# A change to a kernel

A Trainium2 kernel in raw Bass. Each change is traced through the code before it is run; then its result is given, and at the end why.

## The inputs

From the reference program:

~~~python
D_MODEL = 1024
BATCH = 1
SEQ = 512
DEPTH = 1
F32 = jnp.float32
CHUNK = 64
N_BRANCH = 4
BRANCH_WIDTH = D_MODEL
EPS = 1e-6
SSM_HEAD_DIM = 64
SSM_HEADS = BRANCH_WIDTH // SSM_HEAD_DIM
SSM_GROUPS = 4
SSM_STATE = 128
SSM_CONV = 4
SSM_XBC = BRANCH_WIDTH + 2 * SSM_GROUPS * SSM_STATE
LRU_BLOCKS = 16
LRU_BLOCK = BRANCH_WIDTH // LRU_BLOCKS
LRU_CONV = 4
LRU_C = 8.0
RET_HEADS = 8
RET_QK_DIM = 64
RET_V_DIM = BRANCH_WIDTH // RET_HEADS
RET_QK = RET_HEADS * RET_QK_DIM
ROPE_BASE = 10000.0
RWKV_HEAD = 64
RWKV_HEADS = BRANCH_WIDTH // RWKV_HEAD
RWKV_W_LORA = 64
RWKV_A_LORA = 64
RWKV_G_LORA = 128
RWKV_IN = 3 * BRANCH_WIDTH + RWKV_W_LORA + RWKV_A_LORA + RWKV_G_LORA
RWKV_LN_EPS = 64e-5
D_FF = 256 * ((8 * D_MODEL // 3 + 255) // 256)
FFN_CONV = 3
IN_SPLITS = (BRANCH_WIDTH, SSM_XBC, SSM_HEADS,
             BRANCH_WIDTH, BRANCH_WIDTH,
             RET_QK, RET_QK, BRANCH_WIDTH, BRANCH_WIDTH,
             RWKV_IN,
             N_BRANCH * D_MODEL)
def setup_inputs(seed=0):
    out = dict(first_inputs(seed))
    for name, value in second_inputs(seed + 1).items():
        if name != "x":
            out[name + "_2"] = value
    return out
def setup_inputs(seed=0):
    import zlib
    import numpy as np
    out = dict(_drawn_inputs(seed))
    spreads = {}
    factors = {'c_2': 8.0,
     'ctx_2': 8.0,
     'c_ctx_2': 8.0,
     'w_mod_2': 8.0,
     'b_mod_2': 8.0,
     'norm_mix_2': 8.0,
     'norm_ffn_2': 8.0,
     'w_in_2': 8.0,
     'conv_qkv_2': 8.0,
     'a_log_2': 8.0,
     'dt_bias_2': 8.0,
     'gdn_norm_2': 8.0,
     'na_rpb_2': 8.0,
     'w_out_2': 8.0,
     'w_router_2': 8.0,
     'w_gate_2': 8.0,
     'w_up_2': 8.0,
     'w_down_2': 8.0}
    for name, (base, spread) in spreads.items():
        noise = np.random.default_rng([zlib.crc32(name.encode()), seed]).standard_normal(out[name].shape)
        drawn = base * np.exp(spread * noise) if base else spread * noise
        out[name] = __import__('jax').numpy.asarray(drawn.astype(out[name].dtype))
    for name, factor in factors.items():
        out[name] = (out[name] * factor).astype(out[name].dtype)
    return out
~~~

## The kernel

This version passes the check below. Parts that the changes do not touch are left out, as marked.

~~~python
from contextlib import ExitStack
import numpy as np
import concourse.bass as bass
from concourse import mybir
F32 = mybir.dt.float32
ALU = mybir.AluOpType
ACT = mybir.ActivationFunctionType
AX = mybir.AxisListType
P = 128
D = 1024
KT = D // P
T = 512
# ... lines 13 to 41 left out
CONSTS = [("ident", 128), ("ones", 128), ("eps", 1), ("causal", 128), ("headsum", 128), ("fold", 16), ("iota", 128),
# ... lines 43 to 54 left out
def consts():
# ... lines 56 to 59 left out
    put("ident", np.eye(P))
# ... lines 61 to 96 left out
    both = lambda m: np.concatenate([m[:64, :64], m[:64, :64]], axis=0).astype(np.float32)
# ... lines 98 to 126 left out
class Core:
    def __init__(self, nc, ctx, dram):
        self.nc, self.ctx, self.dram = nc, ctx, dram
        self.phases = None
        self.arena = self.sb("arena", PLANES * T)
        self.params = self.sb("params", NCOLS)
        self.cst = self.sb("cst", NCONST)
        self.small = self.sb("small", 256)
        self.mods = self.sb("mods", 160)
        self.ps = ctx.enter_context(nc.psum_tensor("ps", [P, 8, 512], F32))
        self.loaded = [self.sem(f"loaded{i}") for i in range(RING)]
        self.piece_done = self.sem("piece_done")
        self.pieces = 0
        self.ahead = 0
        self.plan, self.planned = [], 0
        self.act_evac = self.sem("act_evac")
        self.dve_evac = self.sem("dve_evac")
        self.conv_done = self.sem("conv_done")
        self.post_done = self.sem("post_done")
        self.n_act = self.n_dve = self.n_conv = self.n_post = 0
        self.st_mul, self.st_cop, self.st_sumd, self.st_sump, self.st_asm, self.st_t = (
            self.sem(f"halves_{x}") for x in ("product", "copied", "sum_dve", "sum_pool", "assembled", "turned"))
        self.n_mul = self.n_cop = self.n_sumd = self.n_sump = self.n_asm = self.n_t = 0
        self.dve_chain = Chain(self.sem("dve_chain"))
        self.act_chain = Chain(self.sem("act_chain"))
# ... lines 152 to 157 stand in the diff
    def sb(self, name, n):
        return self.ctx.enter_context(self.nc.sbuf_tensor(name, [P, n], F32))
    def sem(self, name):
        s = (self.phases or self.ctx).enter_context(self.nc.semaphore(name))
        if self.phases:
            self.used.append(s)
        return s
    def retire(self):
        self.old = self.phases, self.used
        self.phases, self.used = self.ctx.enter_context(ExitStack()), []
    def clear_retired(self, pool):
        for s in self.old[1]:
            pool.sem_clear(s)
    def reuse_retired(self):
        self.old[0].close()
    def pl(self, i, n=1):
        return self.arena[:, i * T:(i + n) * T]
    def col(self, name, i=0, n=1):
        a = COL_AT[name] + i
        return self.params[:, a:a + n]
    def const(self, name, n=None):
        a = CONST_AT[name]
# ... lines 180 to 185 stand in the diff
        @block.sync
        def _(sp):
            for dst, src in moves:
                sp.dma_start(dst, src).then_inc(done, 16)
            sp.wait_ge(done, 16 * len(moves))
def plan(k, step, *args, ring=False, **more):
    k.plan.append((step, args, more, ring))
def run_plan(k):
    for n, (step, args, more, _) in enumerate(k.plan):
        if step is project_phase or step is down_phase or step is experts_phase or step is rwkv_core_phase or "fills" in more:
            following = []
            for later, a, extra, ring in k.plan[n + 1:]:
                if ring:
                    break
                if later is project_phase:
                    following = [p[0] for j in a[1] for p in j["pieces"]][:RING]
                    break
                if later is down_phase:
                    following = down_pieces(a[1])[:RING]
                    break
                if "fills" in extra:
                    following = [f[0] for f in extra["fills"]][:RING]
                    break
                if later is experts_phase:
# ... lines 210 to 229 left out
        for i, (src, _, _) in enumerate(self.fills):
# ... lines 231 to 241 left out
        for _ in range(min(count, KT * len(self.fills) - self.step)):
# ... lines 243 to 262 left out
def project_phase(k, jobs, following=(), beside=None, moves=(), ahead=None, side=None, halves=None, afterwards=None, tail=None, loads=None):
# ... lines 264 to 298 left out
    with nc.Block() as block:
        @block.sync
        def _(sp):
            if ahead is not None:
                ahead.sync(sp)
            for i, (src, _, kn) in enumerate(pieces):
                g = piece0 + i
                if i == RING:
                    if ahead is not None:
                        ahead.sync_later(sp)
                    for dst, other in moves:
                        sp.dma_start(dst, other).then_inc(moved, 16)
                if i < k.ahead:
                    continue
                if g >= RING:
                    sp.wait_ge(k.piece_done, g - RING + 1)
                sp.dma_start(slot(g)[:, :src.shape[-1]], src).then_inc(k.loaded[g % RING], 16)
            if len(pieces) <= RING:
                for dst, other in moves:
                    sp.dma_start(dst, other).then_inc(moved, 16)
            if loads is not None:
                loads(sp)
            load_following(k, sp, following)
            if moves:
                sp.wait_ge(moved, 16 * len(moves))
        if beside is not None:
# ... lines 325 to 330 stand in the diff
            for i, j in enumerate(jobs):
                if side is not None:
                    side.pe(pe, i)
                if i >= BANKS:
                    pe.wait_ge(*evac[i - BANKS])
                out = k.bank(i % BANKS)
                kt = sum(p[2] for p in j["pieces"])
                for src, ka, kn in j["pieces"]:
                    pe.wait_ge(k.loaded[g % RING], 16 * (g // RING + 1))
                    w = slot(g)
                    m = src.shape[-1] // kn
                    if j.get("swap"):
                        for t in range(j["n"] // P):
                            for q in range(kn):
                                if ahead is not None and i == 0 and t == 0:
                                    pe.wait_ge(*ahead.ready_at(ka + q))
                                last = nc.tensor.matmul(out[:, t * m:(t + 1) * m], j["rhs"](ka + q)[:, t * P:(t + 1) * P],
                                                        w[:, q * m:(q + 1) * m], start=(q == 0), stop=(q == kn - 1))
                    else:
                        for n in range(kn):
                            q = (n + 4) % 8 if isinstance(ahead, HeadNorm) and kn == KT else n
                            if ahead is not None and i == 0:
                                if q == 0 and isinstance(ahead, HeadNorm):
                                    ahead.pe_spread(pe)
# ... lines 355 to 456 left out
def down_phase(k, jobs, planes, turned, sums, copies, following=(), beside=None, tail=None):
# ... lines 458 to 493 left out
        return v[:, :, n * HT:(n + 1) * HT]
    def t(p, n):
        if n == "T1":
            return x(p, 0, 1)
        return k.pl(turned[n][p], 2)[:, 0:counts[p] * HT].rearrange("p (q t) -> p q t", t=HT)
    def half(u, n):
        i = PRODUCTS.index(n)
        bank, h = (6, u % 2) if n == "P4" else (3 * (u % 2) + i // 2, i % 2)
        return k.bank(bank)[:, h * HT:(h + 1) * HT]
    def opens(n):
        return PRODUCTS.index(n) % 2 == 0
    evac = lambda c: (k.dve_evac, d0 + c + 1)
    USED_BY = {"S1": "P5", "S3": "P7", "S2": "P6", "S4": "P3"}
    with nc.Block() as block:
        @block.sync
        def _(sp):
            for i, src in enumerate(pieces):
                g = piece0 + i
                if i < k.ahead:
                    continue
                if g >= RING:
                    sp.wait_ge(k.piece_done, g - RING + 1)
                sp.dma_start(slot(g)[:, :src.shape[-1]], src).then_inc(k.loaded[g % RING], 16)
            load_following(k, sp, following)
        if beside is not None:
# ... lines 519 to 524 stand in the diff
                    ins = nc.tensor.matmul(half(u, n), lhs[:, q * P:(q + 1) * P], rhs[:, q, :], start=(p == 0 and q == 0 and opens(n)),
                                           stop=(p == NP - 1 and q == counts[p] - 1), skip_group_check=True)
                ins.then_inc(k.piece_done if n in FREES else made, 1)
            for s in range(STEPS):
                u, p = divmod(s, NP)
                if p == 0 and u >= 2:
                    pe.wait_ge(*evac(2 * u - 3))
                weights_in(pe, s, 0)
                products(s, "P1", part(s, 0, 0), x(p, 0, 0))
                products(s, "P2", part(s, 0, 1), x(p, 1, 0))
                pe.wait_ge(*sum_in(s, "S1"))
                pe.wait_ge(*turn_in(p, "T1"))
                products(s, "P5", plane(s, "S1"), t(p, "T1"))
                pe.wait_ge(*sum_in(s, "S3"))
                products(s, "P7", plane(s, "S3"), t(p, "T3"))
                pe.wait_ge(*sum_in(s, "S2"))
                pe.wait_ge(*turn_in(p, "T2"))
                products(s, "P6", plane(s, "S2"), t(p, "T2"))
                pe.wait_ge(*sum_in(s, "S4"))
                products(s, "P3", plane(s, "S4"), x(p, 1, 1))
                pe.wait_ge(*turn_in(p, "T4"))
                if p == 0 and u >= 1:
                    pe.wait_ge(*evac(2 * u - 1))
                weights_in(pe, s, 1)
                products(s, "P4", part(s, 1, 1), t(p, "T4"))
# ... lines 550 to 650 left out
def fast_phase(k, jobs, h, following=(), beside=None, moves=(), ahead=None, afterwards=None, tail=None, side=None):
# ... lines 652 to 689 left out
    for u in h.units:
        if u[0] == "S":
            _, i, n = u
            at = [free.pop(0) for _ in range(4)]
# ... lines 694 to 697 left out
        else:
            _, i = u
            at = free.pop(0)
# ... lines 701 to 728 left out
        before = splits[u["s"] - 1] if u["s"] else None
# ... lines 730 to 753 left out
    with nc.Block() as block:
# ... lines 755 to 762 left out
                        ahead.sync_later(sp)
                    for dst, other in moves:
                        sp.dma_start(dst, other).then_inc(moved, 16)
                if i < k.ahead:
                    continue
                if g >= RING:
                    sp.wait_ge(k.piece_done, g - RING + 1)
                sp.dma_start(slot(g)[:, :src.shape[-1]], src).then_inc(k.loaded[g % RING], 16)
            if len(pieces) <= RING:
                for dst, other in moves:
                    sp.dma_start(dst, other).then_inc(moved, 16)
            load_following(k, sp, following)
            if moves:
                sp.wait_ge(moved, 16 * len(moves))
        @block.gpsimd
        def _(pool):
            if beside is not None:
                beside(pool)
            if h.pool:
                if opening:
                    pool.wait_ge(*summed(splits[0], "S4"))
                for u in splits[opening:]:
                    sum_op(pool, nc.gpsimd, u, "S1", k.st_sump)
                    sum_op(pool, nc.gpsimd, u, "S3", k.st_sump)
            if afterwards is not None:
# ... lines 788 to 793 stand in the diff
                    last = nc.tensor.matmul(k.bank(b)[:, 0:HT], lhs[:, q * P:(q + 1) * P], rhs[:, q, :], start=(first and q == 0), stop=(q == 3),
                                            skip_group_check=True)
                return last
            def bank_free(at):
                if at[1] is not None:
                    pe.wait_ge(*at[1])
            if ahead is not None:
                ahead.pe(pe)
            added = 0
            for ui, u in enumerate(units):
                i = u["i"]
                for n, (at, source, _) in enumerate(h.folds):
                    if at == ui:
                        pe.wait_ge(*jobs[source]["evac"])
                        if isinstance(ahead, FirstNorm):
                            pe.wait_ge(k.rest_in, 16)
                        if n >= 1:
                            pe.wait_ge(k.fold_out, n)
                        for t in range(jobs[source]["n"] // P):
                            ins = nc.tensor.matmul(k.bank(6)[:, 16 * t:16 * t + 16], jobs[source]["dst"][:, t * P:(t + 1) * P], k.const("fold"),
                                                   start=True, stop=True)
                        ins.then_inc(k.folded, 1)
                if tail is not None and ui >= 2:
                    while added < units[ui - 1]["i"]:
                        tail.add(pe, added)
# ... lines 819 to 1110 left out
    def __init__(self, k, src, dst, weight, scratch, bank=7, n=T, shift=None, early=False, squares=KT):
# ... lines 1112 to 1134 left out
        nc.scalar.activation(self.inv, self.sums, ACT.Ln, scale=1.0 / D, bias=self.k.const("eps")).then_inc(self.inverse, 1)
# ... lines 1136 to 1281 left out
        nc.scalar.activation(self.inv, self.sums, ACT.Ln, scale=1.0 / D, bias=self.k.const("eps")).then_inc(self.inverse, 1)
# ... lines 1283 to 1294 left out
class TwoNorms:
# ... lines 1296 to 1311 left out
    def pe(self, pe):
# ... lines 1313 to 1316 left out
        for t in range(4):
            ins = k.nc.tensor.transpose(k.bank(6)[:, t * P:(t + 1) * P], self.turned[:, t * P:(t + 1) * P], k.const("ident"))
# ... lines 1319 to 1368 left out
def mamba_phase(k, z, xs, bt, ct, w, fills=(), following=()):
# ... lines 1370 to 1398 left out
    with nc.Block() as block:
# ... lines 1400 to 1406 left out
        def _(act):
            nc.scalar.activation(nega, k.col("ssm_a_log", 0, 16), ACT.Exp).then_inc(neg_in, 1)
            act.wait_ge(e_ready, 1)
            nc.scalar.activation(sp_[1], sp_[0], ACT.Exp).then_inc(e_done, 1)
            fill.evict(act, 0, ACT.Copy)
            evicted = 1
            def product_copied(g):
                act.wait_ge(cb_ok, g + 1)
                if g >= 2:
                    act.wait_ge(mult_ok, 4 * (g - 1))
                nc.scalar.activation(cb(g)[:, 0:512], k.bank(0), ACT.Copy)
                nc.scalar.activation(cb(g)[:, 512:896], k.bank(1)[:, 0:384], ACT.Copy)
                nc.scalar.activation(cb(g)[:, 896:1280], k.bank(2)[:, 0:384], ACT.Copy).then_inc(cb_copied, 1)
            product_copied(0)
            for c in range(8):
                for h in (2 * c, 2 * c + 1):
                    act.wait_ge(sub_ok, TT * (h + 1))
                    for i in range(TT):
                        e = ee(h)[:, OFF[i]:OFF[i] + T - P * i]
                        ins = nc.scalar.activation(e, e, ACT.Exp, bias=colr[:, i, h:h + 1])
                    ins.then_inc(exp_ok, 1)
                if c % 2 == 1 and c < 7:
                    product_copied((c + 1) // 2)
                while evicted < len(fills) and KT * (evicted + 1) <= LEAD + EARLY + sum(share[:c]):
                    fill.evict(act, evicted, ACT.Copy)
                    evicted += 1
            for i in range(evicted, len(fills)):
# ... lines 1434 to 1439 stand in the diff
                for i in range(TT):
                    ins = nc.tensor.matmul(cb_out[i], k.pl(bt + g)[:, i * P:(i + 1) * P], k.pl(ct + g)[:, i * P:T], start=True, stop=True)
                ins.then_inc(cb_ok, 1)
            fill.products(pe, LEAD)
            pe.wait_ge(dta_ok, 1)
            for i in range(TT):
                ins = nc.tensor.transpose(k.bank(6)[0:48, i * P:(i + 1) * P], dta[:, i, :], k.const("ident"))
            ins.then_inc(dta_t, 1)
            products_of(0)
            fill.products(pe, EARLY)
            pe.wait_ge(rel_ok, 1)
            for i in range(TT):
                ins = nc.tensor.transpose(k.bank(5)[:, 16 * i:16 * i + 16], rel[0:16, OFF[i]:OFF[i] + P], k.const("ident")[0:16, 0:16])
            ins.then_inc(small_t, 1)
            pe.wait_ge(cb_copied, 1)
            for n in range(8):
                i, part = n // 2, n % 2
                if n >= 2:
                    pe.wait_ge(xdt_ok, n - 1)
                for c in range(4):
                    ins = nc.tensor.transpose(k.bank(n % 2)[:, c * P:(c + 1) * P], k.pl(xs + 4 * part + c)[:, i * P:(i + 1) * P], k.const("ident"))
                ins.then_inc(xs_t, 1)
            pe.wait_ge(xdt_ok, 8)
            for c in range(9):
# ... lines 1464 to 1525 left out
                        for i in range(TT):
                            d = cb(c // 2)[:, OFF[i]:OFF[i] + P]
                            nc.vector.tensor_tensor(d, d, k.const("causal"), ALU.mult).then_inc(masked, 1)
                if c >= 2:
                    u = c - 2
                    dve.wait_ge(y_ok, u + 1)
                    nc.vector.scalar_tensor_tensor(out=k.pl(y0 + u), in0=k.pl(xs + u), scalar=k.col("ssm_d", u), in1=ybank(u), op0=ALU.mult, op1=ALU.add).then_inc(y_out, 1)
                if c < 8:
                    for h in (2 * c, 2 * c + 1):
                        dve.wait_ge(masked, TT * (h // 4 + 1))
                        dve.wait_ge(exp_ok, h + 1)
                        nc.vector.tensor_tensor(ee(h), ee(h), cb(h // 4), ALU.mult).then_inc(mult_ok, 1)
    k.ahead = len(following)
    return y0
def lru_phase(k, gate, xc, r, i, th, fills=(), following=()):
    nc = k.nc
    pl = k.pl
    p8, m8, s0, s1, s2 = (k.small[:, 8 * n:8 * n + 8] for n in range(5))
    e_ready, e_done, p_ok = k.sem("l_e_ready"), k.sem("l_e_done"), k.sem("l_p_ok")
    a_ok, q_ok, s_ok = k.sem("l_a_ok"), k.sem("l_q_ok"), k.sem("l_s_ok")
    x_ok, h_ok = k.sem("l_x_ok"), k.sem("l_h_ok")
    fill = Fill(k, fills, range(8), "l")
    with nc.Block() as block:
        @block.sync
        def _(sp):
# ... lines 1551 to 1556 stand in the diff
            for c in range(8):
                nc.gpsimd.tensor_tensor(pl(i + c), pl(i + c), pl(xc + c), ALU.mult).then_inc(x_ok, 1)
            for c in range(8):
                pool.wait_ge(h_ok, c + 1)
                k.pool_chain(pool, nc.gpsimd.tensor_tensor(pl(gate + c), pl(gate + c), pl(xc + c), ALU.mult))
        @block.scalar
        def _(act):
            act.wait_ge(e_ready, 1)
            nc.scalar.activation(s1, s0, ACT.Exp).then_inc(e_done, 1)
            act.wait_ge(p_ok, 1)
            for c in range(8):
                nc.scalar.activation(pl(th + c), pl(r + c), ACT.Tanh, scale=p8[:, c:c + 1]).then_inc(a_ok, 1)
                nc.scalar.activation(pl(r + c), pl(r + c), ACT.Exp, scale=m8[:, c:c + 1]).then_inc(a_ok, 1)
            for c in range(8):
                act.wait_ge(q_ok, c + 1)
                nc.scalar.activation(pl(th + c), pl(th + c), ACT.Sqrt).then_inc(s_ok, 1)
            for i in range(len(fills)):
                fill.evict(act, i, ACT.Sigmoid)
        @block.vector
        def _(dve):
            link = lambda ins: k.dve_chain(dve, ins)
            link(nc.vector.tensor_scalar(p8, k.col("lru_lam", 0, 8), -1.0, None, ALU.mult))
            softplus_steps(k, dve, None, p8, s0, s1, s2, e_done, e_ready, 0)
            link(nc.vector.tensor_scalar(m8, p8, -8.0, None, ALU.mult))
            nc.vector.tensor_scalar(p8, p8, 8.0, None, ALU.mult).then_inc(p_ok, 1)
# ... lines 1582 to 1605 left out
    def act(self, act, i):
        pass
    def dve(self, dve, i):
        k, nc, n = self.k, self.k.nc, i - self.FIRST
        link = lambda ins: k.dve_chain(dve, ins)
        if 0 <= n < 8:
            x = self.planes[n]
            dve.wait_ge(self.turned, n + 1)
            link(nc.vector.tensor_tensor(self.tmp, k.bank(6 + n % 2), self.sin, ALU.mult))
            link(nc.vector.tensor_tensor(x, x, self.cos, ALU.mult))
            nc.vector.tensor_tensor(x, x, self.tmp, ALU.add).then_inc(self.rotated, 1)
            dve.wait_ge(self.rotated, n + 1)
def ret_phase(k, q, kk, v, g, y, table, w):
    nc = k.nc
    pl = k.pl
    s_ok, d_ok, y_ok, sq_ok, y_out, var_ok, log_ok, root_ok, out_ok = (
        k.sem(f"r_{x}") for x in ("s_ok", "d_ok", "y_ok", "sq_ok", "y_out", "var_ok", "log_ok", "root_ok", "out_ok"))
    tab = pl(table, 8).rearrange("p (h l) -> p h l", l=T)
    vt = pl(v, 8).rearrange("p (i c) -> p i c", c=D)
    ee = lambda h: pl(w, 5)[:, (h % 2) * TRI:(h % 2) * TRI + TRI]
    sq = lambda u: pl(w + 5 + u % 2)
    rt = lambda u: pl(w + 7 + u % 2)
    bank = lambda u: k.bank(6 + u % 2)
    TWOS = 4
# ... lines 1630 to 1635 stand in the diff
                for i in range(TT):
                    for e in range(2):
                        rows = slice(64 * e, 64 * e + 64)
                        ins = nc.tensor.matmul(tri_bank(k, e, i), pl(kk + m)[rows, i * P:(i + 1) * P], pl(q + m)[rows, i * P:T], start=True, stop=True)
                ins.then_inc(s_ok, 1)
            def values(u):
                pe.wait_ge(d_ok, u + 1)
                if u >= 2:
                    pe.wait_ge(log_ok, u - 1)
                for i in range(TT):
                    ins = nc.tensor.matmul(bank(u)[:, i * P:T], vt[:, i, u * P:(u + 1) * P],
                                           ee(u)[:, OFF[i]:OFF[i] + T - P * i], start=(i == 0), stop=(i == 3))
                ins.then_inc(y_ok, 1)
            def squares(u):
                pe.wait_ge(sq_ok, u + 1)
                pe.wait_ge(y_out, u + 1)
                nc.tensor.matmul(bank(u), k.const("ones"), sq(u), start=True, stop=True).then_inc(var_ok, 1)
            scores(0)
            for m in range(TWOS):
                values(2 * m)
                if m + 1 < TWOS:
                    scores(m + 1)
                values(2 * m + 1)
                squares(2 * m)
# ... lines 1660 to 1704 left out
def rwkv_core_phase(k, r, kk, v, sg, a, norm, lora, hs, w, gated, gate_w, merged, last=(), following=()):
# ... lines 1706 to 1717 left out
    S = lambda n: ST[:, (n % 4) * P:(n % 4 + 1) * P]
# ... lines 1719 to 1728 left out
    strict, incl, ident = k.const("strictC"), k.const("inclC"), k.const("identC")
# ... lines 1730 to 1732 left out
    before = lambda p: k.small[:, EC - 1 + 8 * p:EC + 7 + 8 * p].rearrange("p (i q) -> p i q", q=2)
# ... lines 1734 to 1772 left out
        return (sum(share[:n]), sum(share[:n + 1])) if 0 <= n < len(share) else (0, 0)
    a_made_at = lambda p, s: p * len(A) + A.index(s) + 1
    b_made_at = lambda p, s: p * len(B) + B.index(s) + 1
    def users_before(s):
        n = B.index(s)
        found = [[t for t in range(n) if b in B_BANKS[t]] for b in B_BANKS[n]]
        return [B[f[-1]] if f else None for f in found]
    a_steps = lambda beat: A[beat * len(A) // 16:(beat + 1) * len(A) // 16]
    b_steps = lambda beat, turns: [s for s, t in zip(B, B_BEAT) if t == beat and s.startswith("tr") == turns]
    BLOCKS = PAIRS + 4
    with nc.Block() as block:
        @block.sync
        def _(sp):
            sp.dma_start(pl(gate_w, 2), k.dram["lora_g"]).then_inc(gw_in, 16)
            sp.wait_ge(b_made, PAIRS * len(B))
            for n, (src, _) in enumerate(last):
                sp.dma_start(slot(n), src).then_inc(gate_in[n], 16)
            sp.wait_ge(o_ok, PAIRS)
            for c in range(KT):
                sp.dma_start(pl(MRG_PL + c), merged[c]).then_inc(merged_in, 16)
            sp.wait_ge(u_ok, 7 * PAIRS)
            sp.wait_ge(turned, PAIRS - 1)
            sp.wait_ge(bonus_in, PAIRS - 1)
            sp.wait_ge(pool_ok, 6 * PAIRS)
            load_following(k, sp, following)
# ... lines 1798 to 1803 stand in the diff
                        t = chunk(i, q)
                        ins = nc.tensor.matmul(k.bank(b + h)[half(q), 64 * i:64 * i + 64], l[half(h), t], r[half(h), t], start=True, stop=True)
                return ins
            def cells(l, r, b, r_cell=cell):
                for h in range(2):
                    for i in range(TT):
                        for q in range(2):
                            ins = nc.tensor.matmul(k.bank(b)[half(q), cell(h, i)], l[half(q), cell(h, i)], r[half(q), r_cell(h, i)], start=True, stop=True)
                return ins
            def blocks64(l, r, b):
                for h in range(2):
                    for i in range(TT):
                        for q in range(2):
                            other = k.const("ident")[half(q), half(q)] if r is None else r[half(q), cell(h, i)]
                            ins = nc.tensor.matmul(k.bank(b)[half(q), cell(h, i)], l[half(q), cell(h, i)], other, start=True, stop=True)
                return ins
            def turn(src, b, by):
                for i in range(TT):
                    t = slice(i * P, (i + 1) * P)
                    if by is None:
                        ins = nc.tensor.transpose(k.bank(b)[:, t], src[:, t], k.const("ident"))
                    else:
                        ins = nc.tensor.matmul(k.bank(b)[:, t], src[:, t], by, start=True, stop=True)
                return ins
# ... lines 1828 to 2162 left out
        def _(dve):
# ... lines 2164 to 2190 left out
            def step_lt(p):
# ... lines 2192 to 2197 left out
                nc.vector.tensor_tensor(eight(XT(p)), eight(XT(p)), mask8(ident), ALU.add).then_inc(lt_out, 1)
# ... lines 2199 to 2307 left out
def attention_phase(k, q, kt, vt, v, kc, vc, y, w, w2):
    nc = k.nc
    pl = k.pl
    NK = 2 * P + CTX
    heads = [(2 * hp + e, i) for hp in range(4) for i in range(TT) for e in range(2)]
    UNITS = len(heads) // 2
    B = lambda m: pl(w + m % 4)
    Sx = lambda m: pl(w + 4 + m % 6)
    PT = lambda m: pl(w2 + m % 4)
    top = lambda m: k.small[:, 2 * (m % 6):2 * (m % 6) + 1]
    total = lambda m: k.small[:, 2 * (m % 6) + 1:2 * (m % 6) + 2]
    scored = lambda m: k.bank(m % 4)
    turned = lambda m: k.bank(4 + m % 2)
    out = lambda n: k.bank(6 + n % 2)[:, 0:P]
    b_in = [k.sem(f"a_b_in{i}") for i in range(4)]
    s_ok, s_used, max_ok, e_ok, r_ok, p_ok, t_ok, t_out, y_ok, y_out, b_zero = (
        k.sem(f"a_{s}") for s in ("s_ok", "s_used", "max_ok", "e_ok", "r_ok", "p_ok", "t_ok", "t_out", "y_ok", "y_out", "b_zero"))
    v_ok, v_out, p_dve = k.sem("a_v_ok"), k.sem("a_v_out"), k.sem("a_p_dve")
    by_dve = lambda m: m == 1 or m % 4 == 3
    shared = lambda m: ((p_dve if by_dve(m) else p_ok), sum(by_dve(t) == by_dve(m) for t in range(m + 1)))
    with nc.Block() as block:
        @block.sync
        def _(sp):
            for m, (h, i) in enumerate(heads):
                if m >= 4:
                    sp.wait_ge(s_used, m - 3)
# ... lines 2334 to 2339 stand in the diff
                hp, i = heads[2 * n][0] // 2, heads[2 * n][1]
                lhs = lambda e: pl(q + hp)[64 * e:64 * e + 64, i * P:(i + 1) * P]
                a, b = key_tiles(i)
                near = pl(kt + hp).rearrange("p (t c) -> p t c", c=P)[:, a:b + 1:b - a, :]
                for e in range(2):
                    nc.tensor.matmul(scored(2 * n + e)[:, 0:2 * P], lhs(e), near[64 * e:64 * e + 64, :, :], start=True, stop=True)
                for e in range(2):
                    ins = nc.tensor.matmul(scored(2 * n + e)[:, 2 * P:NK], lhs(e), kc[64 * e:64 * e + 64, hp, :], start=True, stop=True)
                ins.then_inc(s_ok, 1)
            def turn(m):
                pe.wait_ge(*shared(m))
                if m < 2:
                    pe.wait_ge(v_out, m + 1)
                else:
                    pe.wait_ge(t_out, m - 1)
                for j in range(4):
                    ins = nc.tensor.transpose(turned(m)[:, j * P:(j + 1) * P], Sx(m)[:, j * P:(j + 1) * P], k.const("ident"))
                ins.then_inc(t_ok, 1)
            def values(n):
                hp, i = heads[2 * n][0] // 2, heads[2 * n][1]
                pe.wait_ge(t_out, 2 * n + 2)
                if n < 2:
                    pe.wait_ge(v_out, TT)
                else:
                    pe.wait_ge(y_out, n - 1)
# ... lines 2365 to 2372 left out
            for t in range(TT):
                for c in range(4):
                    ins = nc.tensor.transpose(k.bank(4 + t)[:, c * P:(c + 1) * P], pl(vt + c)[:, t * P:(t + 1) * P], k.const("ident"))
# ... lines 2376 to 2449 left out
class GdnColumns:
# ... lines 2451 to 2477 left out
    def pe_rows(self, pe):
        nc, k = self.k.nc, self.k
        pe.wait_ge(self.g_ok, 1)
        nc.tensor.matmul(k.bank(6)[0:48, 0:P], self.g, k.const("ident"), start=True, stop=True)
        nc.tensor.matmul(k.bank(6)[0:48, P:2 * P], self.g, k.const("flip"), start=True, stop=True).then_inc(self.rows_in, 1)
    def pe_columns(self, pe):
        nc, k = self.k.nc, self.k
        pe.wait_ge(self.rows_ok, 1)
        for n in range(2):
            ins = nc.tensor.transpose(k.bank(7)[:, 48 * n:48 * n + 48], self.rows[:, n * P:(n + 1) * P], k.const("ident")[0:48, 0:48])
# ... lines 2488 to 2498 left out
    def dve(self, dve):
# ... lines 2500 to 2509 left out
        for n, t in enumerate((63, 127, 0, 64)):
            link(nc.vector.tensor_scalar(ends[:, n * P:(n + 1) * P], k.const("ones"), k.const("ident")[:, t:t + 1], None, ALU.mult))
# ... lines 2512 to 2522 left out
        before = sums16.rearrange("p (q b) -> p q b", b=4)[:, :, 0:3].unsqueeze(3).broadcast_to([48, 4, 3, 16])
# ... lines 2524 to 2681 left out
def gdn_phase(k, q, kv, ctx_kv, cp, y, planes, late, fills):
# ... lines 2683 to 2695 left out
    S = lambda n, d: S_[2 * (n % 2) + d]
# ... lines 2697 to 2715 left out
    ident, identC = k.const("ident"), k.const("identC")
    incl = lambda g: k.const(("inclC", "inclTC")[direction(g)])
    after = lambda g: k.const(("strictTC", "strictC")[direction(g)])
# ... lines 2719 to 2721 left out
    both = lambda b: k.ps[:, b[0]:b[1] + 1, 0:256]
# ... lines 2723 to 2768 left out
        n = ORDER.index((s, g))
        mine = s in ON_DVE
        return (m_dve if mine else m_act), sum((t[0] in ON_DVE) == mine for t in ORDER[:n + 1])
    a_made_at = lambda s, g: 12 * g + A.index(s) + 1
    def a_out(s, g):
        return (a_act, 4 * g + int(s[1:])) if s[0] == "Y" else (a_dve, 8 * g + 2 * int(s[-1]) - (s[1] == "T"))
    a_steps = lambda beat: A[beat * len(A) // BEATS:(beat + 1) * len(A) // BEATS]
    lats_before = lambda g: max(g - 2, 0)
    chunk = lambda b, beat: (b - 4) // 2 if b >= 4 and b % 2 == 0 and (b - 4) // 2 < 3 else None
    chunk_out = lambda n: 2 * (n - 4)
    fill_in, fill_made, fill_out = (k.sem(f"g_fill_{x}") for x in ("in", "made", "out"))
    FILL_AT = {(7, beat): 1 for beat in range(0, 16, 2)}
    FILL_AT.update({(8, beat): 2 for beat in range(0, 16, 2)})
    fill_planes = A_SET[0] + [F]
    fills_before = lambda b, beat: sum(n for at, n in FILL_AT.items() if at < (b, beat))
    fills_ended = lambda b, beat: range(fills_before(b, beat) // 4, (fills_before(b, beat) + FILL_AT.get((b, beat), 0)) // 4)
    with nc.Block() as block:
        @block.sync
        def _(sp):
            sp.wait_ge(xv_ok, 2 * 4 + 2)
            sp.wait_ge(lm_ok, 5 * 4 + 5)
            sp.wait_ge(m_made, made_at("XT5", 4))
            sp.wait_ge(*out_at("QK", 5))
            for n, (src, _, _) in enumerate(fills):
# ... lines 2793 to 2798 stand in the diff
                        other = ident[rows(z), rows(z)] if r is None else r[rows(z), cell(t)]
                        ins = nc.tensor.matmul(k.bank(b)[rows(z), cell(t)], l[rows(z), cell(t)], other, start=True, stop=True)
                return ins
            def to_tiles(b, l, r):
                for h in range(4):
                    for z, ti in ((0, 0), (1, 1), (0, 1), (1, 0)):
                        c = cell(4 * ti + h)
                        left = ident[rows(z), rows(z)] if l is None else l[rows(z), c]
                        ins = nc.tensor.matmul(k.bank(b[z])[rows(ti), cell(h)], left, r[rows(z), c], start=True, stop=True)
                return ins
            def to_chunks(b, l, r):
                for h in range(4):
                    for ti, z in ((0, 0), (1, 1), (0, 1), (1, 0)):
                        c = turned_cell(z, h)
                        ins = nc.tensor.matmul(k.bank(b[ti])[rows(z), cell(h)], l[rows(ti), c], r[rows(ti), c], start=True, stop=True)
                return ins
            def in_tiles(b, l, r):
                for z in range(2):
                    for h in range(4):
                        for ti in range(2):
                            c = turned_cell(z, h)
                            ins = nc.tensor.matmul(k.bank(b)[rows(ti), c], l[rows(ti), c], r[rows(ti), c], start=True, stop=True)
                return ins
            def step_a(s, g):
# ... lines 2823 to 2846 left out
            def step_m(s, g):
# ... lines 2848 to 2873 left out
                elif s[:2] in ("kt", "vt"):
                    o = token(g, int(s[2]), 0)
                    for h in range(4):
                        src = (key if s[0] == "k" else value)(g, h)[:, o:o + P]
                        ins = nc.tensor.transpose(k.bank(b)[:, wide(h)], src, ident)
# ... lines 2879 to 3044 left out
        def _(pool):
# ... lines 3046 to 3059 left out
            for b in range(BLOCKS):
                for beat in range(BEATS):
# ... lines 3062 to 3094 left out
                    if 2 <= b < GROUPS + 2:
                        g = b - 2
                        e = 2 * lats_before(g)
                        if lat(g) and beat in (9, 13):
# ... lines 3099 to 3103 left out
                            tt(heads(DIAGE), ident.unsqueeze(1).broadcast_to([P, 4, P]), by_head(C_EGC, g, ti)).then_inc(diage_ok, 1)
# ... lines 3105 to 3218 left out
def route_phase(k, norm, router, logits, lg, work, msk, slot_t, ht, x, loads):
# ... lines 3220 to 3232 left out
    with nc.Block() as block:
# ... lines 3234 to 3248 left out
            link(nc.vector.reciprocal(sm, sm))
            nc.vector.tensor_tensor(lg, lg, bc(sm), ALU.mult).then_inc(a_ok, 1)
            dve.wait_ge(t_ok, 1)
            left = k.bank(0)[0:E, :]
            for _ in range(rounds):
                link(nc.vector.max(m8, left))
                link(nc.vector.match_replace(W, m8, left, -1.0))
                left = W
            link(nc.vector.tensor_scalar(M, W, -1.0, None, ALU.is_equal))
            link(nc.vector.tensor_tensor_scan(W, ones, M, 0.0, ALU.mult, ALU.add))
            nc.vector.tensor_tensor(W, W, M, ALU.mult).then_inc(s_ok, 1)
            dve.wait_ge(back, 1)
            link(nc.vector.tensor_copy(slot_t, k.bank(1)[:, 0:TT * E].rearrange("p (i e) -> p i e", e=E)))
        @block.scalar
        def _(act):
            norm.act(act)
            act.wait_ge(c_ok, 1)
            nc.scalar.activation(columns, k.bank(3)[:, 0:16 * TT].rearrange("p (i m) -> p i m", m=16)[:, :, 0], ACT.Copy).then_inc(c_out, 1)
            act.wait_ge(sub_ok, 1)
            nc.scalar.activation(lg, lg, ACT.Exp).then_inc(e_ok, 1)
            act.wait_ge(c_out, 1)
            for n in range(8):
                act.wait_ge(h_ok, n + 1)
                nc.scalar.activation(htv[:, n // 2, (n % 2) * 512:(n % 2) * 512 + 512], k.bank(4 + n % 4), ACT.Copy,
# ... lines 3273 to 3278 stand in the diff
            for i in range(TT):
                ins = nc.tensor.matmul(k.bank(3)[:, 16 * i:16 * i + 16], norm.rt[:, i * P:(i + 1) * P], k.const("ident")[:, 0:16], start=True, stop=True)
            ins.then_inc(c_ok, 1)
            pe.wait_ge(m_ok, 1)
            for i in range(TT):
                ins = nc.tensor.matmul(k.bank(2)[:, i * E:(i + 1) * E], logits[:, i * P:(i + 1) * P], k.const("fold"), start=False, stop=True,
                                       skip_group_check=True)
            ins.then_inc(l_ok, 1)
            pe.wait_ge(a_ok, 1)
            for i in range(TT):
                ins = nc.tensor.transpose(k.bank(0)[0:E, i * P:(i + 1) * P], lg[:, i, :], k.const("ident"))
            ins.then_inc(t_ok, 1)
            for n in range(8):
                if n >= 4:
                    pe.wait_ge(h_out, n - 3)
                for c in range(4):
                    ins = nc.tensor.transpose(k.bank(4 + n % 4)[:, c * P:(c + 1) * P], k.pl(x + 4 * (n % 2) + c)[:, (n // 2) * P:(n // 2 + 1) * P], k.const("ident"))
                ins.then_inc(h_ok, 1)
            pe.wait_ge(s_ok, 1)
            for i in range(TT):
                ins = nc.tensor.transpose(k.bank(1)[:, i * E:(i + 1) * E], W[:, i * P:(i + 1) * P], k.const("ident")[0:E, 0:E])
            ins.then_inc(back, 1)
def expert_order():
    order = []
# ... lines 3303 to 3319 left out
def experts_phase(k, lg, slot_t, ht, sel, selg, xe, hid, hid_t, ye, gt, x, scale, late, norm, out, gain, shift, following=()):
# ... lines 3321 to 3346 left out
    wide = lambda n: P * len(groups[n])
    parts = [2 * len(pairs) for pairs in groups]
    parts_to = [sum(parts[:n + 1]) for n in range(len(groups))]
    XE = lambda n: pl(xe, 4)[:, 0:KT * wide(n)].rearrange("p (c s) -> p c s", s=wide(n))
    G = lambda p: pl(gt + p % 2)
    gather_bank = lambda n: 0 if n else 6
    sum_bank = lambda u, c: (4, 5, 0, 1)[c % 4] if u == PAIRS - 1 else 4 + c % 2
    htv = pl(ht, 8).rearrange("p (i c) -> p i c", i=TT)
    SEL = lambda n: pl(sel, 2)[:, 0:TT * wide(n)].rearrange("p (i s) -> p i s", i=TT)
    SELG = pl(selg)
    iota = lambda ne: k.const("iota")[:, 1:65].unsqueeze(1).unsqueeze(1).broadcast_to([P, TT, ne, 64])
    of_experts = lambda t, e, ne: t[:, :, e:e + ne].unsqueeze(3).broadcast_to([P, TT, ne, 64])
    with nc.Block() as block:
        @block.sync
        def _(sp):
            for i, (m, e, q) in enumerate(order):
                g = base + i
                if i < k.ahead or RING <= i < EARLY:
                    continue
                if i >= SLOTS:
                    sp.wait_ge(k.piece_done, g - SLOTS + 1)
                sp.dma_start(slot(g), expert_source(k, m, e, q)).then_inc(loaded(g)[0], 16)
            for c in range(KT):
                sp.wait_ge(*norm.ready_at(c))
                sp.dma_start(out[c * P:(c + 1) * P, :], norm.dst(c)).then_inc(k.out_done, 16)
# ... lines 3372 to 3377 stand in the diff
                    pe.wait_ge(sel_ok, n + 1)
                per = 512 // wide(n)
                for i in range(TT):
                    ins = nc.tensor.matmul(k.bank(gather_bank(n) + c // per)[:, (c % per) * wide(n):(c % per + 1) * wide(n)], htv[:, i, c * P:(c + 1) * P],
                                           SEL(n)[:, i, :], start=(i == 0), stop=(i == TT - 1))
                if c % per == per - 1:
                    ins.then_inc(x_ok, 1)
            def gates(p):
                pe.wait_ge(gate_ok, p + 1)
                if p >= 2:
                    pe.wait_ge(sc_out, 8 * (p - 1))
                for i in range(TT):
                    ins = nc.tensor.transpose(k.bank(4)[:, i * P:(i + 1) * P], SELG[:, i * P:(i + 1) * P], k.const("ident"))
                ins.then_inc(g_ok, 1)
            def turn(u):
                pe.wait_ge(hid_ok, u + 1)
                if u >= 1:
                    pe.wait_ge(y_out, u)
                for f in range(8):
                    ins = nc.tensor.transpose(k.bank(6 + f // 4)[:, (f % 4) * P:(f % 4 + 1) * P], H[:, f * P:(f + 1) * P], k.const("ident"))
                ins.then_inc(t_ok, 1)
            def scatter(u, c):
                if c == 0:
                    pe.wait_ge(y_out, u + 1)
                    pe.wait_ge(g_out, min(u + 2, PAIRS))
# ... lines 3403 to 3844 left out
~~~

## The check

Each version is built for the chip and then run in the instruction-level simulator with its race detector on. The run must end, and the outputs must be finite and agree with the reference within bounds. A version can fail by a data race, a semaphore race, a deadlock, NaN or inf, wrong values, a read of memory that it has not written, or a refusal by the build. The simulator fills memory that was never written with NaN and refuses most reads of bytes that still belong to an earlier tile.

## Change 1, to the kernel above

~~~diff
--- before.py
+++ after.py
@@ -152,6 +152,7 @@
         self.pool_chain = Chain(self.sem("pool_chain"))
         self.rms = [self.sem(f"rms_{s}") for s in ("squared", "summed", "inverse", "root", "ready")]
         self.n_rms = 0
+        self.spare_products = [0, 2, 3, 2, 2, 0, 0, 7, 2, 10, 0, 9, 0, 7, 7, 12, 0, 0, 3, 3, 0, 2]
         self.out_done = self.sem("out_done")
         self.spread_in = [self.sem(f"spread_in{n}") for n in range(4)]
         self.phases, self.used = self.ctx.enter_context(ExitStack()), []
@@ -180,6 +181,9 @@
         return self.cst[:, a:a + (n or dict(CONSTS)[name])]
     def bank(self, b):
         return self.ps[:, b, :]
+    def keep_busy(self):
+        for _ in range(self.spare_products.pop(0)):
+            self.nc.tensor.matmul(self.bank(0)[:, 0:P], self.const("ident"), self.const("ident"), start=True, stop=True)
 def load_phase(k, moves, done=None):
     done = done or k.sem(f"moved{k.nc.next_id()}")
     with k.nc.Block() as block:
@@ -325,6 +329,7 @@
             block.gpsimd(beside)
         @block.tensor
         def _(pe):
+            k.keep_busy()
             g = piece0
             if ahead is not None:
                 ahead.pe(pe)
@@ -519,6 +524,7 @@
             block.gpsimd(beside)
         @block.tensor
         def _(pe):
+            k.keep_busy()
             def products(s, n, lhs, rhs):
                 u, p = divmod(s, NP)
                 for q in range(counts[p]):
@@ -788,6 +794,7 @@
                 afterwards(pool)
         @block.tensor
         def _(pe):
+            k.keep_busy()
             def halved(u, n, lhs, rhs, first=True):
                 b = u["banks"][n][0]
                 for q in range(4):
@@ -1434,6 +1441,7 @@
                 fill.evict(act, i, ACT.Copy)
         @block.tensor
         def _(pe):
+            k.keep_busy()
             def products_of(g):
                 if g >= 1:
                     pe.wait_ge(cb_copied, g)
@@ -1551,6 +1559,7 @@
             fill.sync(sp, following)
         @block.tensor
         def _(pe):
+            k.keep_busy()
             fill.products(pe, KT * len(fills))
         @block.gpsimd
         def _(pool):
@@ -1630,6 +1639,7 @@
     with nc.Block() as block:
         @block.tensor
         def _(pe):
+            k.keep_busy()
             def scores(m):
                 if m >= 1:
                     pe.wait_ge(d_ok, 2 * m)
@@ -1798,6 +1808,7 @@
             sp.wait_ge(merged_in, 16 * KT)
         @block.tensor
         def _(pe):
+            k.keep_busy()
             def products(l, r, b):
                 for i in range(TT):
                     for h, q in ((0, 0), (1, 1), (1, 0), (0, 1)):
@@ -2334,6 +2345,7 @@
                 sp.dma_start(B(m)[:, 0:2 * P], k.dram["rpb"][h, i]).then_inc(b_in[m % 4], 16)
         @block.tensor
         def _(pe):
+            k.keep_busy()
             def scores(n):
                 if n >= 2:
                     pe.wait_ge(s_used, 2 * n - 2)
@@ -2793,6 +2805,7 @@
                 sp.dma_start(fill_planes[n], src).then_inc(fill_in, 16)
         @block.tensor
         def _(pe):
+            k.keep_busy()
             def cells(b, l, r):
                 for t in range(8):
                     for z in range(2):
@@ -3273,6 +3286,7 @@
                                      scale=columns[:, n // 2:n // 2 + 1]).then_inc(h_out, 1)
         @block.tensor
         def _(pe):
+            k.keep_busy()
             pe.wait_ge(router.offset_ok, 1)
             nc.tensor.matmul(by_token, k.const("ones"), router.offset.unsqueeze(1).broadcast_to([P, TT, E]), start=True, stop=False, skip_group_check=True)
             pe.wait_ge(norm.root, norm.base + 1)
@@ -3372,6 +3386,7 @@
             sp.wait_ge(k.out_done, 16 * KT)
         @block.tensor
         def _(pe):
+            k.keep_busy()
             g = base
             def gather(n, c):
                 if c == 0:
~~~

### Trace

1. The hunks, in order.
- `Core.__init__`: adds `self.spare_products`, a Python list of 22 integers. It touches no device memory.
- `Core.keep_busy`: pops the head of the list and emits that many matmuls. Each writes `bank(0)[:, 0:P]` and reads `const("ident")` as both operands, with `start=True, stop=True`, and has no wait or increment.
- `project_phase`, `down_phase`, `fast_phase`: one call at the head of the tensor stream, before any wait.
- `mamba_phase`, `lru_phase`, `ret_phase`, `rwkv_core_phase`: the same.
- `attention_phase`, `gdn_phase`, `route_phase`, `experts_phase`: the same.

2. Operand legality. `ps` is `[P, 8, 512]` F32, so `bank(0)[:, 0:P]` is 128 partitions by 128 fp32 columns, or 512 bytes of a 2 KiB bank. `const("ident")` is width 128 from `("ident", 128)`, so lhsT is [128,128], rhs is [128,128] and the output is [128,128]. Both inputs lie in SBUF from partition 0, and the output is PSUM fp32. `put("ident", np.eye(P))` makes the product the finite identity. This closes: nothing is out of bounds or of a wrong dtype.

3. The list. Its entries are 0,2,3,2,2,0,0,7,2,10,0 (11 so far), then 9,0,7,7,12,0,0,3,3,0,2 (11 more), 22 in all. Does any run of phases pop a 23rd time? An empty `pop(0)` would raise while the kernel is built. The assembly of `k.plan` is not printed, so the number of phase calls cannot be formed. The printed `run_plan` iterates `k.plan` once, and each tensor block body calls `keep_busy` once. The printed lines show neither an excess nor a shortfall. A shortfall would be harmless.

4. Is `ident` written before the first read? The first pop is 0, so the first of these phases emits no read. A non-first phase emits the first 2 matmuls. Could part of the constants still be landing? `fast_phase` has `if isinstance(ahead, FirstNorm): pe.wait_ge(k.rest_in, 16)` before it reads `const("fold")`. So in the opening phase PE itself waits on a late load that the fold read needs, and no extra read precedes that wait because its count is 0. Which columns `rest_in` covers is in lines left out. If `ident` came with the early part, the wait for it is in lines left out. If it came with the late part, the PE wait in the opening phase covers it when folds are present. No printed line writes `cst` later, so no write-after-read arises from the new reads.

5. Is the previous phase's use of bank 0 over when the spare products write it? The new matmuls have no wait of their own, so the boundary between blocks, or a wait that PE passed before them, has to order them.
- `project_phase` trip i=0: `if i >= BANKS: pe.wait_ge(*evac[i - BANKS])` is false, and `out = k.bank(0)`. The only printed wait before it is `k.loaded[...]`, a weight load, which can be satisfied early because `load_following` prefetches. It says nothing about an earlier phase's evacuation.
- `down_phase` s=0: `half(0, "P1")` is bank 0, half 0, and `p == 0 and u >= 2` is false. Again only weights are awaited.
- `attention_phase`: `scored(0)` is bank 0, and `n >= 2` is false at n=0.
These unprotected first writes need every engine to have joined at the block's end. The printed phase structure supports the boundary: `retire` and `clear_retired` clear semaphores of an older set, and arena planes are handed from one block to another under fresh names. Under that boundary, an evacuation of the old bank 0 cannot meet the new matmuls.

6. Does data survive in bank 0 from one block into the next? That would be destroyed even with a barrier. For `project_phase` with more than zero jobs, job 0 writes bank 0 itself, and `down_phase` P1 likewise. In `mamba_phase`, ScalarE copies `k.bank(0)` in `product_copied(0)` after `cb_ok >= 1`, an increment that follows `products_of(0)`, so that data is made in the block. In `route_phase`, `left = k.bank(0)[0:E, :]` is read after `dve.wait_ge(t_ok, 1)`, and the transposes that fill it come in the same block. In `experts_phase`, bank 0 is a gather or sum bank with `gather_bank(0)` = 6. The printed things that might span blocks lie elsewhere: the norm has `bank=7` as default, `TwoNorms` uses bank 6, and `GdnColumns` uses banks 6 and 7. `tri_bank` in `ret_phase` and the fold accumulation in `bank(6)` of `fast_phase` are filled within their blocks. No printed line reads bank 0 from a previous block.

7. Does `start=True` spoil an accumulation? The Trainium skill's page on PSUM says a `first_mm` clears `has_written` over the whole 2 KiB bank for the quadrants written, so all of bank 0's bits are cleared and then set on columns 0 to 127. A following group without a start on those columns would add the identity. In `down_phase`, `opens(n)` is true for PRODUCTS of even index. If the first product issued in bank 0 were the non-opening one, columns 256 to 511 would be affected only through cleared bits, which overwrite. P1 is issued first at u=0, p=0, q=0. `half` takes bank i//2 and h i%2, so if "P1" has index 0 it opens bank 0 with start, and this clears the stale bits. The definition of PRODUCTS is left out. In the passing code the opener must clear the bank's bits before its partner writes, as bits there are left from earlier phases, so the same clear removes the spare product's bits.

8. `route_phase`: `by_token` is opened with `start=True`, followed by `start=False` matmuls into `k.bank(2)`. `by_token` is not printed in full, but the accumulating target is bank 2, whose bits a bank 0 start does not touch. `ret_phase` values use `start=(i == 0)` in banks 6 and 7. `project_phase` swap uses `start=(q == 0)`. The scores in attention and the transposes in route, which also write bank 0, start afresh.

9. Collisions inside the block. Could VectorE or ScalarE touch bank 0 while the spare products run? In attention, readers of `scored` follow `s_ok`, incremented by the last matmul of `scores(n)`. In mamba the reader follows `cb_ok`. In route it follows `t_ok`, and in lru the evictions follow `fill.products`. Each increment sits on a PE matmul later than the spare ones. The Trainium skill's TensorE page states that matmuls start and complete in program order, so an increment from a later matmul implies the spare ones have ended. Of the early non-PE work printed, `nega` in mamba and p8 in lru are in SBUF.

10. Spare products against one another and against the first real bank 0 write: up to 12 writes to the same columns, one engine, in issue order. The page on PSUM says PSUM writes land in issue order, and one tile position is used, so there is no row-tile conflict. In `ret_phase`, `tri_bank` with 64-row operands may use row tiles of half height. If its first writes reach bank 0 right after a full-array matmul, the ordering question is between a full 128-row tile and a half tile. The printed `for e in range(2)` loop writes `tri_bank(k, e, i)` for both halves, and the placement is left out. A full-array matmul occupies both row halves, so a later one cannot overtake it given in-order completion. `attention_phase` has its full-array `bank(4 + t)` transposes printed, which bring no bank 0 write of their own.

11. Semaphores and deadlock: the matmuls increment nothing and wait for nothing, so the running counts `piece_done`, `dve_evac` and `act_evac` keep their values, and no cycle can form.

12. Weighing. The riskiest new access is the unguarded write of `bank(0)[:, 0:P]` at phase entry. It is closed by the first trips of `project_phase` and `down_phase`, which already write bank 0 with only weight loads awaited, and by readers whose semaphores come from later PE matmuls. Left over are the unprinted number of phase calls and a possible carried value in bank 0 in an unprinted stretch. Neither is shown, so the forecast is that the version passes.

Verdict before the run: it passes the check (chance of passing: 88 in 100).

### Result

The version passed the check. It also gave the right result on a Trainium2 chip.

## Why change 1 passed

A near version failed with a data race:

~~~text
PsumBankConflict: PSUM bank conflict (core 0): Activation READ(ps) and the earlier PE WRITE(ps) both use PSUM bank 7, partitions 0-31, and nothing orders them: the earlier instruction is PE instruction #6102 and engine Activation is only synchronized with PE instructions through #6100.
Prior Instruction I-14216 :  PE Matmult out=[dt.float32@ps_set+3584:[[4096, 128], [1, 128]]] in=[dt.float32@cst_set:[[5922, 128], [1, 128]], dt.float32@cst_set:[[5922, 128], [1, 128]]] start_tensor_calc=True stop_tensor_calc=True tile_size=(128, 128) tile_position=(0, 0) 
[cut]
~~~

From that version to this one:

~~~diff
--- before.py
+++ after.py
@@ -184,5 +184,5 @@
     def keep_busy(self):
         for _ in range(self.spare_products.pop(0)):
-            self.nc.tensor.matmul(self.bank(7)[:, 0:P], self.const("ident"), self.const("ident"), start=True, stop=True)
+            self.nc.tensor.matmul(self.bank(0)[:, 0:P], self.const("ident"), self.const("ident"), start=True, stop=True)
 def load_phase(k, moves, done=None):
     done = done or k.sem(f"moved{k.nc.next_id()}")
~~~

The risky spot is the unguarded write at phase entry. `keep_busy` waits for nothing, so the target bank must hold nothing that the new block's other engines still read.

Bank 0 meets this in the printed code. `project_phase` takes `out = k.bank(i % BANKS)` for job 0, with no eviction wait at i = 0. The P1 product of `down_phase` also opens there, if "P1" has index 0 (`PRODUCTS` is not printed). Printed bank 0 readers wait for a later PE matmul: `cb_ok` in mamba, `t_ok` in route. In attention the increment of `s_ok` is printed, but its readers are left out. The Trainium skill's TensorE page says matmuls complete in program order, so those increments cover the spare products.

The near version differs only in `self.bank(7)[:, 0:P]`. Its message names Activation reading bank 7 while ordered with PE only through #6100, and the spare write is #6102. So that read waits on nothing PE issues after the spare product. The one printed norm signature with a bank defaults to `bank=7`, and ScalarE reads `self.sums` for `ACT.Ln`; the line that places `self.sums` is left out. The reader is likely such a sum, finished by PE before the spare products and read afterwards; the message does not name it.

The deciding rule is the message's: two engines on one PSUM bank and partitions need an order. The skill's PSUM page gives the same rule per bank and quadrant.

The trace in hindsight. The forecast was right. Steps 5, 6 and 9 decided it: block starts already write bank 0, no printed value is carried in it, and its printed readers wait on later PE work. Step 6 also placed the norm in bank 7.

Step 5 is false in "The only printed wait before it is `k.loaded[...]`": the swap path also prints `pe.wait_ge(*ahead.ready_at(ka + q))`. Step 12 repeats the slip in "with only weight loads awaited". Step 6 is false in "the fold accumulation in `bank(6)`": those matmuls have `start=True, stop=True`.

Step 3 left the phase count open, step 4 assumed which phase pops first, step 5 inferred the block boundary, step 7 leaned on an unprinted `PRODUCTS`, and step 9 put attention's readers behind `s_ok`, though those readers are not printed. The list does hold 22 entries. The pass settles that it is not overrun, that `ident` is written in time and that no needed bank 0 value is lost.

To carry over. When wait-free dummy matmuls are added at the head of a phase, check that their PSUM bank carries no value into the phase and that every read or write of that bank there by another engine follows a wait on a PE matmul, transpose or drain issued after them.
